# A change to a kernel

A Trainium2 kernel in raw Bass. Each change is traced through the code before it is run; then its result is given, and at the end why.

## The inputs

From the reference program:

~~~python
D_MODEL = 1024
BATCH = 1
SEQ = 256
DEPTH = 1
EPS = 1e-6
CONV_WIDTH = 4
N_BRANCHES = 3
GMLP_WIDTH = D_MODEL
GMLP_GROUPS = 8
GMLP_GROUP_DIM = GMLP_WIDTH // GMLP_GROUPS
GMLP_CHUNK = 128
LRU_WIDTH = D_MODEL
LRU_HEADS = 8
LRU_HEAD_DIM = LRU_WIDTH // LRU_HEADS
LRU_C = 8.0
SSD_WIDTH = D_MODEL
SSD_HEAD_DIM = 64
SSD_HEADS = SSD_WIDTH // SSD_HEAD_DIM
SSD_GROUPS = 4
SSD_HEADS_PER_GROUP = SSD_HEADS // SSD_GROUPS
SSD_STATE = 128
SSD_CHUNK = 128
SSD_CONV_DIM = SSD_WIDTH + 2 * SSD_GROUPS * SSD_STATE
MLP_HIDDEN = 4 * D_MODEL
GMLP_IN = 2 * GMLP_WIDTH
LRU_IN = 2 * LRU_WIDTH
SSD_IN = SSD_WIDTH + SSD_CONV_DIM + SSD_HEADS
GATE_IN = N_BRANCHES * D_MODEL
D_IN = GMLP_IN + LRU_IN + SSD_IN + GATE_IN
SPLIT_POINTS = (GMLP_IN,
                GMLP_IN + LRU_IN,
                GMLP_IN + LRU_IN + SSD_WIDTH,
                GMLP_IN + LRU_IN + SSD_WIDTH + SSD_CONV_DIM,
                GMLP_IN + LRU_IN + SSD_IN)
HEAD_DIM = 64
ATT_HEADS = 8
D_FF = 2816
def setup_inputs(seed=0):
    out = dict(first_inputs(seed))
    for name, value in second_inputs(seed + 1).items():
        if name != "x":
            out[name + "_2"] = value
    return out
def setup_inputs(seed=0):
    import zlib
    import numpy as np
    out = dict(_drawn_inputs(seed))
    spreads = {}
    factors = {'lru_b_r': 8.0,
     'lru_b_i': 6.653,
     'rwkv_w2_2': 2.798,
     'rwkv_k_k_2': 2.768,
     'rwkv_lnx_w_2': 3.679,
     'rwkv_lnx_b_2': 22.2,
     'ffn2_post_g_2': 3.543,
     'attn_out_g_2': 2.824,
     'rwkv_r_k_2': 2.892}
    for name, (base, spread) in spreads.items():
        noise = np.random.default_rng([zlib.crc32(name.encode()), seed]).standard_normal(out[name].shape)
        drawn = base * np.exp(spread * noise) if base else spread * noise
        out[name] = __import__('jax').numpy.asarray(drawn.astype(out[name].dtype))
    for name, factor in factors.items():
        out[name] = (out[name] * factor).astype(out[name].dtype)
    return out
~~~

## The kernel

This version passes the check below. Parts that the changes do not touch are left out, as marked.

~~~python
from contextlib import ExitStack
import numpy as np
import concourse.bass as bass
from concourse import mybir
F32 = mybir.dt.float32
F32R = mybir.dt.float32r
BF16 = mybir.dt.bfloat16
ALU = mybir.AluOpType
ACT = mybir.ActivationFunctionType
AX_X = mybir.AxisListType.X
P = 128
T = 256
# ... lines 13 to 17 left out
WRING = 6
# ... lines 19 to 24 left out
ATT_HEADS = 8
HD = 64
AB = 4
RC = 64
NRC = T // RC
# ... lines 30 to 49 left out
        self.name, self.dram, self.first, self.n = name, dram, first, n
        self.start, self.slot, self.operand, self.kt, self.lead = start, slot, operand, kt, lead
class Mixed:
    def __init__(self, name, operand, hidden, order):
        self.name, self.operand, self.hidden, self.order = name, operand, hidden, order
        self.tile, self.slot = {}, {}
# ... lines 56 to 61 left out
class Plan:
    def __init__(self):
        self.segs, self.mixed, self.tiles, self.rings, self.before = {}, {}, [], [], []
# ... lines 65 to 79 left out
    def seg(self, name, dram, first, n, operand, kt=KB, lead=0, by_token=False, order=None):
        self.segs[name] = Segment(name, dram, first, n, len(self.tiles), len(self.rings), operand, kt, lead)
# ... lines 82 to 85 left out
    def mix(self, name, operand, hidden, order, dram):
        m = self.mixed[name] = Mixed(name, operand, hidden, order)
        self.phase()
        for at_, (kind, j) in enumerate(order):
            m.tile[kind, j], m.slot[kind, j] = len(self.tiles), len(self.rings)
            source, index = dram(kind, j)
# ... lines 92 to 95 left out
    order = [("up", 0), ("up", 1)]
# ... lines 97 to 102 left out
    order = [(kind, j) for j in (0, 1) for kind in ("gate", "up")]
# ... lines 104 to 108 left out
def plan():
# ... lines 110 to 133 left out
    p.seg("out_2", "w_out_2", 0, 8, "y_mix", by_token=True)
# ... lines 135 to 143 left out
def stream_parts(p, i=0):
    return 4 * p + 2 * sum(q < p for q in RENEWED) + i + 2 * (p in RENEWED and i > 2)
def turned_parts(p, i=0):
    return 4 * p + sum(q < p for q in RENEWED) + i + (p in RENEWED)
# ... lines 148 to 164 left out
    def settle(self, back=0):
        self.eng.wait_ge(self.sem, self.n - back)
SMALL_EVENTS = (
# ... lines 168 to 171 left out
    "v_mm v_gelu v_mean v_sq v_var v_sqrt v_norm rs_turned gws mix_mm "
    "lru_conv ri_mm ri_sig gated_in lru_at lru_q lru_sqrt "
    "hid_t hid_hi acc_done tok_ev tok_sq tok_sd turned op_hi inv_h inv_wide mean_h h_root gains_in x_gained "
    "rope_in att_in masks_in padded us_in lora_in lora_mm lora_sig g_ev kk_norm kd_in "
    "l_ex decay_exp r_scaled wt_made bonus_in bonus_mm q_swap k_swap rope_ev "
    "vt_mm vt_ev s_mm s_red s_exp p_tr p_ev o_mm o_ev o_sq o_sqrt o_fin o_tr "
    "v_tok_mm v_tok_ev kka cb_made cbaq_made y_att_ev aq_mm z_ev nt_in bc_mm bc_ev half_mm "
    "tt_first u_mm u_ev t_ev tt_mm tt_ev bonus_ev y_taken "
    "x_mm x_ev sa_mm sa_ev yy_mm ss_mm ss_ev y_sq y_sqrt y_norm y_fm y_inner"
).split()
def allocate(nc, ctx):
    k = Kit()
    k.nc = nc
    def sb(name, shape, dtype=F32):
        return ctx.enter_context(nc.sbuf_tensor(name, shape, dtype))
    raw_at = -(-nc.sbuf_base // 32) * 32
    k.raw = sb("raw_ring", [P, WRING, TILE])
    k.wlo = nc.alloc_sbuf_tensor_at("weight_lo", [P, WRING, TILE], F32R, offset=raw_at)
    k.whi = sb("weight_hi", [P, WRING, TILE], F32R)
# ... lines 191 to 209 left out
    k.arena = sb("arena", [P, arena_floats + 6 * KB * T])
# ... lines 211 to 216 left out
    k.slots = [ctx.enter_context(nc.psum_tensor(f"product{i}", [P, 512], F32)) for i in range(RING)]
# ... lines 218 to 224 left out
    k.landed = [ctx.enter_context(nc.semaphore(f"landed{i}")) for i in range(WRING)]
    k.s = {name: ctx.enter_context(nc.semaphore(name)) for name in SMALL_EVENTS}
    k.plan = plan()
    k.segs, k.mixed = k.plan.segs, k.plan.mixed
# ... lines 229 to 231 left out
    k.before = k.plan.before
# ... lines 233 to 236 left out
    uses = {g.operand: g.start + g.n for g in k.segs.values()}
# ... lines 238 to 240 left out
    uses["hn"] = k.segs["gate_b"].start + 8
    uses["hn_mix"] = k.segs["att_v"].start + 4
# ... lines 243 to 313 left out
    k.en = region(17952, 8)
    k.kd = region(20000, 8)
    k.cb, k.aq = (k.arena[:, tail + at_:tail + at_ + 4096].rearrange("p (d c b w t) -> p d c b w t", d=2, c=NRC, b=AB, w=2)
# ... lines 317 to 334 left out
    k.xs, k.sa, k.st = units(0), units(512), units(2048)
# ... lines 336 to 342 left out
class Small:
    def __init__(self, k):
# ... lines 345 to 360 left out
        self.sp = s[:, 328:368]
# ... lines 362 to 382 left out
        self.h_inv = s[:, 600:602]
        self.h_invs = s[:, 600:604]
# ... lines 385 to 390 stand in the diff
            (k.tri[:], "tri"), (k.wdt[:], "w_dt"), (Small(k).dtb_alog, "dt_rows"))
    sp.dma_start(k.x[:, 0:4, :], a["x"][:, 0:4, :]).then_inc(k.s["x_in"], 16)
    for t, (dram, index, w) in enumerate(k.plan.tiles):
        slot = t % WRING
        if t == 1:
            sp.dma_start(k.x[:, 4:8, :], a["x"][:, 4:8, :]).then_inc(k.s["x_half"], 16)
        for what in range(2):
            if t == qk.start + 4 * what + 10:
                sp.wait_ge(k.s["evacuated"], qk.slot + 4 * what + 4)
                if what:
                    sp.wait_ge(k.s["bonus_in"], 1)
                x, swapped = k.by_sine[what], k.swapped[what]
                for to, from_ in ((0, 32), (32, 0), (64, 96), (96, 64)):
                    sp.dma_start(swapped[to:to + 32], x[from_:from_ + 32]).then_inc(k.s["k_swap" if what else "q_swap"], 16)
        if t >= WRING:
            sp.wait_ge(k.s["tiles_used"], t - WRING + 1)
# ... lines 407 to 413 stand in the diff
        sp.dma_start(out[:, m, cols], k.x_tok[:, m, cols]).then_inc(k.s["x_in"], 16)
    sp.wait_ge(k.s["x_in"], 96)
def gpsimd_program(k, pool):
    def low_parts(first, last):
        for t in range(first, last):
            slot, w = t % WRING, k.widths[t]
            pool.wait_ge(k.s["hi_ready"], t + 1)
            for part in (slice(0, w // 2), slice(w // 2, w)):
                last = k.nc.gpsimd.tensor_tensor(k.wlo[:, slot, part], k.raw[:, slot, part],
                                                 k.whi[:, slot, part].bitcast(F32), ALU.subtract)
            last.then_inc(k.s["lo_ready"], 1)
    before_rwkv = k.segs["out_2"].start
    pool.wait_ge(k.s["op_ready"], KB)
    low_parts(1, before_rwkv)
# ... lines 428 to 434 stand in the diff
        k.nc.gpsimd.tensor_tensor(b_, chunks(k.ia[:, 4 * d:4 * d + 4, :]), chunks(k.en[:, 4 * d:4 * d + 4, :]),
                                  ALU.mult).then_inc(k.s["cb_made"], 1)
    pool.wait_ge(k.s["rope_ev"], 3)
    def first_inverse(j):
        if j >= 2:
            pool.wait_ge(k.s["u_mm"], 10 * (j // 2 - 1) + 9 + j % 2)
        for d in (1, 0):
            rows = slice(HD * d, HD * d + HD)
            pool.wait_ge(k.s["z_ev"], 4 * j + 4 - 2 * d)
            k.nc.gpsimd.tensor_tensor(k.nt[j % 2][rows], k.z4[j][rows, d, :, :, 0, :].rearrange("p h b t -> p (h b) t"),
                                      k.stack[rows].unsqueeze(1).to_broadcast([HD, 8, RC]), ALU.add).then_inc(k.s["nt_in"], 1)
            pool.wait_ge(k.s["nt_in"], 2 * j + 2 - d)
# ... lines 447 to 449 left out
    pool.wait_ge(k.s["cb_made"], 2)
    first_inverse(0)
    first_inverse(1)
    ahead = before_rwkv + 5
    low_parts(before_rwkv, ahead)
    pool.wait_ge(k.s["lo_ready"], ahead)
    first_inverse(2)
    first_inverse(3)
    low_parts(ahead, k.total)
def block_product(k, ps, slot, op, b, blocks):
    n = slice(b * P, (b + 1) * P)
# ... lines 461 to 464 left out
def leading(k, pe, t0, n0, op, kt):
    pe.wait_ge(k.s["lo_ready"], t0 + LEAD)
    for b in range(kt):
        pe.wait_ge(k.s["op_ready"], op.base + b + 1)
        for i in range(LEAD):
            last = block_product(k, k.product[n0 + i][:, 0:T], (t0 + i) % WRING, op, b, kt)
            if b == kt - 1:
                last.then_inc(k.s["tiles_used"], 1)
def tile_product(k, pe, t, n, op, kt, first=False):
# ... lines 474 to 476 left out
    for b in range(kt):
        if first:
            pe.wait_ge(k.s["op_ready"], op.base + b + 1)
        last = block_product(k, k.product[n][:, 0:T], t % WRING, op, b, kt)
    last.then_inc(k.s["tiles_used"], 1)
def high_products(k, slot, op, ps, b):
    weights, mm = slice(b * P, (b + 1) * P), k.nc.tensor.matmul
# ... lines 484 to 511 left out
def dense(k, pe, name, after=None, ahead=None):
    seg = k.segs[name]
# ... lines 514 to 528 left out
def token_product(k, pe, t, op, j, n, order, ready=None):
    mm, slot, b = k.nc.tensor.matmul, t % WRING, j % KB
    pe.wait_ge(k.s["lo_ready"], t + 1)
    if ready is None:
        pe.wait_ge(k.s["op_ready"], op.base + j + 1)
    else:
        pe.wait_ge(k.s["y_inner"], ready)
    for m, half in order:
        tok = slice(m * P, (m + 1) * P)
        hi, lo = op.hi[:, b, tok], op.lo[:, b, tok]
        ps, cols = k.bank[2 * m + half][:], slice(512 * half, 512 * half + 512)
        mm(ps, hi, k.whi[:, slot, cols], start=j == 0, stop=False)
        mm(ps, lo, k.whi[:, slot, cols], start=False, stop=False)
        last = mm(ps, hi, k.wlo[:, slot, cols], start=False, stop=j == n - 1)
        if j == n - 1 and (m, half) != (1, 1):
            last.then_inc(k.s["acc_done"], 1)
    if order[-1] == (1, 1):
        last.then_inc(k.s["tiles_used"], 1)
# ... lines 547 to 577 left out
def tensor_program(k, pe):
# ... lines 579 to 611 left out
        slot = (seg.start + b) % WRING
# ... lines 613 to 628 left out
    for two in (BY_TOKENS[0:2], BY_TOKENS[2:4]):
# ... lines 630 to 639 left out
    def cb(ch):
# ... lines 641 to 694 left out
    dense(k, pe, "u", after=ssd_inputs, ahead=v_taken)
# ... lines 696 to 761 left out
        elif i in (3, 5):
# ... lines 763 to 771 left out
        mm(k.bank[2 + b % 2][:, T:512], k.wi[:, b, :], k.xb[:, b, :], start=True, stop=True).then_inc(s["ri_mm"], 1)
    dense(k, pe, "gate_a", after=recurrent_gates)
    dense(k, pe, "branch_a")
# ... lines 775 to 783 stand in the diff
            token_product(k, pe, seg.start + b, k.made[seg.operand], b, seg.n, order)
        last_rows(seg.start + seg.n - 2, k.made[seg.operand], seg.n, order)
# ... lines 786 to 793 left out
    def mixed(name, order, scale_behind=None):
        m = k.mixed[name]
        op, hid = k.made[m.operand], k.made[m.hidden]
        n = sum(kind == "down" for kind, _ in m.order)
        first = m.order[0]
        leading(k, pe, m.tile[first], m.slot[first], op, KB)
        for kind, j in m.order[LEAD:]:
            t, slot = m.tile[kind, j], m.slot[kind, j]
            if kind == "down":
                if j == 0:
                    pe.wait_ge(s["evacuated"], m.slot[first] + LEAD)
                if j < n - 2:
                    token_product(k, pe, t, hid, j, n, order)
# ... lines 807 to 818 left out
    turn_stream(k, pe, FFN1_P, k.segs["rwkv_in"].slot, True)
# ... lines 820 to 826 left out
    both_rows = (slice(0, HD), slice(HD, P))
    def by_head(out, lhs, rhs, start=True, stop=True):
        for rows in (slice(0, HD), slice(HD, P)):
            last = mm(out[rows], lhs[rows], rhs[rows], start=start, stop=stop)
        return last
    def behind_rwkv(i):
        if i == LEAD:
            stream_scale(True)
        if i == 6:
            pe.wait_ge(s["rope_in"], 48)
            pe.wait_ge(s["lora_in"], 1)
            pe.wait_ge(s["evacuated"], k.segs["rwkv_in"].slot + LEAD)
            lora(0, k.us[:, 12, :], 0, both_rows).then_inc(s["lora_mm"], 1)
        if i == 9:
            pe.wait_ge(s["lora_sig"], 8)
            pe.wait_ge(s["evacuated"], k.segs["rwkv_in"].slot + 2)
# ... lines 843 to 845 left out
    def behind_qk(i):
        if i == 0:
# ... lines 848 to 852 left out
            for ch in range(NCH):
                for b in range(AB):
                    last = mm(k.bank[0][:, 8 * ch + 2 * b:8 * ch + 2 * b + 2], k.kk_sq[:, b, ch * P:(ch + 1) * P],
                              k.blk[:, ::HD], start=True, stop=True)
            last.then_inc(s["kk_norm"], 1)
        if i == 2:
            pe.wait_ge(s["lora_in"], 2)
            lora(2, k.us[:, 14, :], 2, (slice(0, P),)).then_inc(s["lora_mm"], 1)
# ... lines 861 to 869 left out
        if i == 7:
# ... lines 871 to 875 left out
            last.then_inc(s["bonus_mm"], 1)
    dense(k, pe, "qk", after=behind_qk)
    def values_by_token(i):
        seg, op = k.segs["att_v"], k.made["hn_mix"]
        t = seg.start + i
        slot = t % WRING
        pe.wait_ge(s["lo_ready"], t + 1)
        if i == 0:
            pe.wait_ge(s["evacuated"], k.segs["qk"].slot + 6)
# ... lines 885 to 898 left out
    def scores(n):
        if n:
            pe.wait_ge(s["s_red"], 2 * n)
            pe.wait_ge(s["bc_ev"], 3)
# ... lines 903 to 912 left out
    def turned_probabilities(h):
        pe.wait_ge(s["s_exp"], h + 1)
        if h:
            pe.wait_ge(s["o_ev"], h)
# ... lines 917 to 931 left out
    def attention(p):
# ... lines 933 to 936 left out
        else:
            if h < ATT_HEADS:
# ... lines 939 to 942 left out
            if 2 <= h < ATT_HEADS + 2:
                weighted_values(h - 2)
    def attention_by_feature():
        pe.wait_ge(s["o_fin"], 1)
        pe.wait_ge(s["bc_ev"], 6)
        for b in range(AB):
            chunks = k.turn_bank[b // 2][:, (b % 2) * T:(b % 2 + 1) * T].rearrange("p (c t) -> p c t", c=NRC)
# ... lines 950 to 953 left out
    half = lambda n: slice(HD * n, HD * n + HD)
    chunk = lambda d, j: NRC - 1 - j if d else j
# ... lines 956 to 962 left out
    SPARE_BANKS = (k.bank[2], k.slots[1])
    def chunk_products(j, d, banks):
        c_ = chunk(d, j)
        for b in range(AB):
            for h in range(2):
                last = mm(banks[h][:, b * P:(b + 1) * P], k.cb[half(h), d, c_, b].rearrange("p w t -> p (w t)"),
                          k.aq[half(h), d, c_, b].rearrange("p w t -> p (w t)"), start=True, stop=True)
        last.then_inc(s["aq_mm"], 1)
    def keys_by_token(j, banks):
        for d in range(2):
            for b in range(AB):
                last = k.nc.tensor.transpose(banks[d][:, b * P:(b + 1) * P],
                                             k.cb[:, d, chunk(d, j), b].rearrange("p w t -> p (w t)"), k.ident[:])
        last.then_inc(s["bc_mm"], 1)
    def values_window(n):
        bank = k.slots[1]
        pe.wait_ge(s["bc_ev"], 4)
        if n:
            pe.wait_ge(s["v_tok_ev"], n)
# ... lines 982 to 989 left out
        last.then_inc(s["v_tok_mm"], 1)
# ... lines 991 to 994 left out
    def level_left(j, level):
        pe.wait_ge(s["t_ev"], nth(j, level, 5))
        if level == 1:
            pe.wait_ge(s["z_ev"], (8, 8, 12, 14)[j])
            pe.wait_ge(s["bc_ev"], 2)
        per_unit(LANES[j % 2][1], k.nt[j % 2], k.tc[j % 2]).then_inc(s["u_mm"], 1)
    def level_both(j, level):
        pe.wait_ge(s["u_ev"], nth(j, level, 5))
        if level == 1:
            pe.wait_ge(s["tt_first"], j + 1)
        else:
            pe.wait_ge(s["tt_ev"], nth(j, level - 1, 5))
        per_unit(LANES[j % 2][0], k.uc[j % 2], k.ttc[j]).then_inc(s["tt_mm"], 1)
    blocks = [0]
    def block_end(last):
        blocks[0] += 1
        last.then_inc(s["half_mm"], 1)
        return blocks[0]
    def product(bank, out, u, lhs, rows, rhs, start=False, stop=False):
        return mm(column(bank, u)[half(out)], lhs, rhs, start=start, stop=stop, skip_group_check=True)
    y_block = [0]
# ... lines 1016 to 1025 stand in the diff
                for d in range(2):
                    r = half(1 - d)
                    last = product(x, d, 4 * h + b, z[r, d, h, b, 0, :], r, values_of(j, d)[r, b, h, :],
                                   start=h + b == 0, stop=j == 0 and h == 1 and b == AB - 1)
        if j == 0:
            last.then_inc(s["x_mm"], 1)
        else:
            for b in range(AB):
                for d in range(2):
# ... lines 1035 to 1040 stand in the diff
                last = product(y, d, 4 * d + b, z[r, d, d, b, 1, :], r, values_of(j, d)[r, b, d, :], start=b == 0)
        y_block[0] = block_end(last)
        if j:
            pe.wait_ge(s["half_mm"], x_block)
            for b in range(AB):
                for d in range(2):
                    r = half(d)
                    last = product(x, d, 4 * d + b, aq[r, d, chunk(d, j), b, 0, :], r, st[r, 4 * d + b, :], stop=b == AB - 1)
            last.then_inc(s["x_mm"], 1)
        pe.wait_ge(s["half_mm"], y_block[0])
        for b in range(AB):
            for d in range(2):
                r = half(1 - d)
                last = product(y, 1 - d, 4 * d + b, z[r, d, 1 - d, b, 1, :], r, values_of(j, d)[r, b, 1 - d, :])
        if j:
            for d in range(2):
                for b in range(AB):
                    for h in range(2):
                        r = half(h)
                        last = product(y, h, 4 * d + b, aq[r, d, chunk(d, j), b, 1, :], r, st[r, 4 * d + b, :])
        y_block[0] = block_end(last)
    def solve(j):
        pe.wait_ge(s["x_ev"], j + 1)
        pe.wait_ge(s["tt_ev"], nth(j, 5, 5))
        per_unit(k.chain_bank, k.ttc[j], k.xs).then_inc(s["sa_mm"], 1)
    def to_state(j):
        pe.wait_ge(s["sa_ev"], j + 1)
        state, y, z, sa = k.chain_bank, k.y_bank, k.z4[j], k.sa
        if j + 1 < NRC:
            tok = k.tok[j]
            for b in range(AB):
                for d in range(2):
                    r = half(1 - d)
                    product(state, d, 4 * d + b, tok[r, d, b, d, :], r, values_of(j, d)[r, b, d, :], start=b == 0)
            for b in range(AB):
                for d in range(2):
                    r = half(d)
                    last = product(state, 1 - d, 4 * d + b, tok[r, d, b, 1 - d, :], r, sa[r, 4 * (1 - d) + b, :])
            s_block = block_end(last)
        pe.wait_ge(s["half_mm"], y_block[0])
        for b in range(AB):
            for d in range(2):
                r = half(d)
                last = product(y, 1 - d, 4 * d + b, z[r, d, 1 - d, b, 1, :], r, sa[r, 4 * (1 - d) + b, :])
        y_block[0] = block_end(last)
        if j + 1 < NRC:
            pe.wait_ge(s["half_mm"], s_block)
            for b in range(AB):
                for d in range(2):
                    r = half(1 - d)
                    product(state, 1 - d, 4 * d + b, tok[r, d, b, 1 - d, :], r, values_of(j, d)[r, b, 1 - d, :])
            for b in range(AB):
                for d in range(2):
                    r = half(d)
                    last = product(state, d, 4 * d + b, tok[r, d, b, d, :], r, sa[r, 4 * d + b, :], stop=b == AB - 1)
            last.then_inc(s["ss_mm"], 1)
        pe.wait_ge(s["half_mm"], y_block[0])
        for b in range(AB):
            for d in range(2):
                r = half(d)
                last = product(y, d, 4 * d + b, z[r, d, d, b, 1, :], r, sa[r, 4 * d + b, :], stop=b == AB - 1)
        last.then_inc(s["yy_mm"], 1)
    pe.wait_ge(s["evacuated"], k.segs["qk"].slot + 8)
    attention(0)
    pe.wait_ge(s["cbaq_made"], 3)
    pe.wait_ge(s["cb_made"], 1)
    chunk_products(0, 1, LANES[0])
    pe.wait_ge(s["cb_made"], 2)
    chunk_products(0, 0, LANES[1])
    pe.wait_ge(s["s_red"], 2)
    chunk_products(1, 1, SPARE_BANKS)
    attention(3)
    pe.wait_ge(s["z_ev"], 2)
    chunk_products(1, 0, LANES[0])
    pe.wait_ge(s["z_ev"], 4)
    keys_by_token(0, LANES[1])
    weighted_values(0)
# ... lines 1118 to 1129 stand in the diff
        level_left(0, level)
        level_left(1, level)
        attention(4 + 2 * level)
        if level < 5:
            values_window(level - 1)
        level_both(0, level)
        attention(5 + 2 * level)
        if level == 5:
            pe.wait_ge(s["s_red"], ATT_HEADS)
            pe.wait_ge(s["v_tok_ev"], 4)
            chunk_products(2, 1, SPARE_BANKS)
        level_both(1, level)
    pe.wait_ge(s["tt_ev"], nth(0, 5, 5))
    chunk_products(2, 0, LANES[0])
    attention(16)
    pe.wait_ge(s["tt_ev"], nth(1, 5, 5))
    chunk_products(3, 1, LANES[1])
    attention(17)
# ... lines 1148 to 1153 stand in the diff
    def half_row(n):
        if n == 0:
            pe.wait_ge(s["tt_ev"], nth(2, 5, 5))
# ... lines 1157 to 1160 left out
        token_product(k, pe, out_2.start + j, k.made["y_mix"], j, out_2.n, BY_TOKENS[2 * (n % 2):2 * (n % 2) + 2])
    def inner_tokens(j):
        token_product(k, pe, out_2.start + j, k.made["y_mix"], j, out_2.n, BY_TOKENS[0:2], j - AB + 1 + (j - AB + 1) % 2)
    def outer_tokens(j, half):
        token_product(k, pe, out_2.start + j, k.made["y_mix"], j, out_2.n, BY_TOKENS[2 + half:3 + half])
    def feature_major(n):
        pe.wait_ge(s["y_norm"], n + 1)
        for b in range(AB):
            for i, c_ in enumerate(((1, 2), (0, 3))[n]):
# ... lines 1170 to 1192 stand in the diff
    half_row(2)
    to_state(2)
    half_row(3)
    from_state(3)
    solve(3)
    half_row(4)
    feature_major(0)
    to_state(3)
# ... lines 1201 to 1207 left out
    for half in range(2):
        for j in range(AB, out_2.n):
# ... lines 1210 to 1212 left out
def vector_evacuate(k, v, name, write, first=0, last=None):
    seg = k.segs[name]
# ... lines 1215 to 1219 left out
def vector_to_scalar(k, v, name, first=0, last=None):
# ... lines 1221 to 1227 left out
def make_operand(k, v, steps, name, first, src, scalar=None):
# ... lines 1229 to 1262 left out
def gated_sum(k, v, steps, gate, first=False):
# ... lines 1264 to 1267 left out
            k.nc.vector.tensor_tensor(m, product, g, ALU.mult).then_inc(k.s["evacuated"], 1)
# ... lines 1269 to 1271 left out
            k.nc.vector.tensor_tensor(m, product, m, ALU.add).then_inc(k.s["evacuated"], 1)
    return write
def merged_sum(k, v, steps, gate):
    op = k.made["merged"]
    v.wait_ge(k.s["tiles_used"], op.free)
    def write(i, t, j, q, product):
# ... lines 1278 to 1282 left out
        by_chunk = lambda x: x.rearrange("p (c t) -> p c t", c=NRC)
# ... lines 1284 to 1292 left out
        v.sem_inc(k.s["evacuated"], 1)
        v.sem_inc(k.s["op_ready"], 1)
    return write
def vector_program(k, v):
    s, c, nv = k.s, Small(k), k.nc.vector
    st = Steps(v, s["step_v"])
# ... lines 1299 to 1331 left out
            k.nc.vector.tensor_tensor(o, product, k.rs[:], ALU.mult).then_inc(s["evacuated"], 1)
# ... lines 1333 to 1496 left out
    def halves(name, first, bank):
# ... lines 1498 to 1500 left out
        two = bank[:].rearrange("p (b t) -> p b t", b=2)
# ... lines 1502 to 1504 left out
        nv.tensor_tensor(lo, two, hi.bitcast(F32), ALU.subtract).then_inc(s["op_ready"], 2)
    def mixed_values(n):
        v.wait_ge(s["mix_mm"], n + 1)
        two, bank = slice(2 * n, 2 * n + 2), k.bank[n % 2]
# ... lines 1509 to 1533 left out
    def lru(half, step):
        blocks = [slice(4 * half + 2 * n, 4 * half + 2 * n + 2) for n in range(2)]
        banks = k.bank[2 * half:2 * half + 2]
# ... lines 1537 to 1668 left out
    def renew(p, row):
# ... lines 1670 to 1676 left out
        for i, (m, half) in enumerate(BY_TOKENS):
# ... lines 1678 to 1684 left out
            else:
# ... lines 1686 to 1688 left out
                weighted(1, slice(768, 1024)).then_inc(s["tok_ev"], 1)
# ... lines 1690 to 1709 left out
                nv.tensor_tensor(k.pre[:, ring, :], k.product[n][:, 0:T], k.rs[:], ALU.mult).then_inc(s["evacuated"], 1)
# ... lines 1711 to 1742 left out
            nv.tensor_tensor(o, product, k.rs[:], ALU.mult).then_inc(s["evacuated"], 1)
        return write
    first = k.segs["rwkv_in"].slot
# ... lines 1746 to 1780 left out
    def directed_keys(d):
        v.wait_ge(s["kd_in"], d + 1)
        shifted(15)
        d4 = slice(4 * d, 4 * d + 4)
        st.do(nv.tensor_tensor(k.kd[:, d4, :], k.kd[:, d4, :], k.us[:, 4:8, :], ALU.mult))
    def kk_and_a():
        st.settle()
        v.wait_ge(s["kk_norm"], 8)
        for d in range(2):
            for n in range(2):
                two = wide(k.ia[:, 4 * d + 2 * n:4 * d + 2 * n + 2, :])
                st.do(nv.scalar_tensor_tensor(two, two, -1.0, k.bank[n][:], ALU.mult, ALU.mult))
        st.settle()
        v.sem_inc(s["kka"], 1)
    def bonus():
        st.settle()
        st.do(nv.tensor_tensor(k.bonus[:], k.kd[:, 0:4, :], k.kd[:, 4:8, :], ALU.add))
# ... lines 1798 to 1802 left out
    def bonus_values():
        v.wait_ge(s["bonus_mm"], 1)
        v.wait_ge(s["k_swap"], 64)
        for n in range(2):
            nv.tensor_tensor(k.bv[:, 2 * n:2 * n + 2, :], k.bank[2 + n][:].rearrange("p (b t) -> p b t", b=2),
                             k.us[:, 8 + 2 * n:10 + 2 * n, :], ALU.mult).then_inc(s["bonus_ev"], 1)
    by_chunk = lambda x: x.rearrange("p b (c t) -> p b c t", c=NRC)
    of_block = lambda x, d, w: x[:, d, :, :, w, :].rearrange("p c b t -> p b c t")
    wt = sm[:, 176:208].rearrange("p (u j) -> p u j", u=8)
    def decayed_keys():
# ... lines 1813 to 1815 left out
        for d in range(2):
            for n in range(2):
                two = slice(4 * d + 2 * n, 4 * d + 2 * n + 2)
                last = nv.tensor_tensor(of_block(k.aq, d, 0)[:, 2 * n:2 * n + 2],
                                        by_chunk(k.bank[n][:].rearrange("p (b t) -> p b t", b=2)),
                                        by_chunk(k.lx[:, two, :]), ALU.mult)
        last.then_inc(s["kk_norm"], 1)
    def decayed_queries():
        v.wait_ge(s["decay_exp"], 3)
        for d in range(2):
            st.do(nv.tensor_tensor(of_block(k.aq, d, 1), by_chunk(k.us[:, 0:4, :]),
                                   by_chunk(k.lc[:, 4 * d:4 * d + 4, :]), ALU.mult))
        v.wait_ge(s["wt_made"], 2)
# ... lines 1829 to 1840 stand in the diff
        st.do(nv.tensor_tensor(k.qk[:, i, :], product, k.pre[:, 0, :], ALU.mult))
        nv.tensor_tensor(k.by_sine[what][:, b, :], product, k.pre[:, 1, :], ALU.mult).then_inc(s["evacuated"], 1)
    def rope(what, first, n):
        blocks = slice(first, first + n)
# ... lines 1845 to 1851 left out
    for i, b in enumerate(RWKV_ORDER):
        seg = k.segs["rwkv_in"]
# ... lines 1854 to 1866 left out
    for i in range(12):
        if i < 8:
            vector_evacuate(k, v, "qk", rotated_in_part, i, i + 1)
        if i == 1:
            norm_columns()
# ... lines 1872 to 1877 stand in the diff
            bonus()
        elif i == 5:
            kk_applied()
            kk_and_a()
# ... lines 1882 to 1893 stand in the diff
        v.wait_ge(s["s_mm"], h + 1)
        if h >= 2:
            v.wait_ge(s["p_tr"], h - 1)
        for it in range(NCH):
            row = slice(it * T, it * T + T)
            last = nv.tensor_tensor_reduce(k.att_s[:, h % 2, row], k.score_banks[h % 2][:, row], k.att_mask[:, it, :],
                                           -(HD ** -0.5), HIGHEST, ALU.add, ALU.min,
                                           sm[:, 80 + 2 * h + it:81 + 2 * h + it])
        last.then_inc(s["s_red"], 1)
    def attention_out(h):
# ... lines 1904 to 1908 left out
        nv.tensor_tensor(k.att_o[:, :, h * 64:(h + 1) * 64], k.prob_bank[:, 0:P].rearrange("p (i q) -> p i q", i=2),
                         den.unsqueeze(2).to_broadcast([P, 2, 64]), ALU.mult).then_inc(s["o_ev"], 1)
    def attention(p):
        h = p // 2
        if h < ATT_HEADS:
            attention_scores(h)
        if 2 <= h < ATT_HEADS + 2:
            attention_out(h - 2)
    squares = k.att_p.rearrange("p a b -> p (a b)")
    def attention_squares():
        v.wait_ge(s["o_ev"], ATT_HEADS)
# ... lines 1920 to 1930 left out
    def attention_lows():
        op = k.made["y_mix"]
        for b in range(AB):
            v.wait_ge(s["y_att_ev"], 2 * (b // 2) + 2)
# ... lines 1935 to 1940 left out
    SPARE_BANKS = (k.bank[2], k.slots[1])
    flat = lambda x: x.rearrange("p u t -> p (u t)")
    def chunk_products(j, d, banks):
        v.wait_ge(s["aq_mm"], 2 * j + 2 - d)
        for h in range(2):
            nv.tensor_tensor(k.z4[j][:, d, h].rearrange("p b w t -> p b (w t)"), banks[h][:].rearrange("p (b n) -> p b n", b=AB),
                             k.edges[:, d:d + 1, :].to_broadcast([P, AB, P]), ALU.mult).then_inc(s["z_ev"], 1)
    def first_turned(j):
        v.wait_ge(s["tt_first"], j + 1)
        nv.transpose(flat(k.tc[j % 2]), flat(k.ttc[j])).then_inc(s["t_ev"], 1)
    def nth(j, level, levels):
        return 2 * levels * (j // 2) + 2 * (level - 1) + j % 2 + 1
    def level_left(j, level):
        v.wait_ge(s["u_mm"], nth(j, level, 5))
        nv.tensor_tensor(k.uc[j % 2], units(LANES[j % 2][1]), k.levels[:, level:level + 1, :].to_broadcast([P, 8, RC]),
                         ALU.mult).then_inc(s["u_ev"], 1)
# ... lines 1957 to 1959 left out
    def new_state(j):
        v.wait_ge(s["ss_mm"], j + 1)
        w = wt[:, :, j].unsqueeze(2).to_broadcast([P, 8, RC])
        if j:
            st.do(nv.tensor_tensor(k.st, units(k.chain_bank), k.st, ALU.add))
            st.settle()
            nv.tensor_tensor(k.st, k.st, w, ALU.mult).then_inc(s["ss_ev"], 1)
        else:
            nv.tensor_tensor(k.st, units(k.chain_bank), w, ALU.mult).then_inc(s["ss_ev"], 1)
    def outputs(j):
        v.wait_ge(s["yy_mm"], j + 1)
        y = by_way(units(k.y_bank))
        o = (k.ytok[:, 0:4:3], k.ytok[:, 1:3], k.ytok[:, 2:0:-1], k.ytok[:, 3::-3])[j]
        if j < NRC // 2:
            nv.tensor_copy(o, y).then_inc(s["y_taken"], 1)
        else:
            v.wait_ge(s["y_taken"], NRC // 2)
            nv.tensor_tensor(o, y, o, ALU.add).then_inc(s["y_taken"], 1)
    def y_norm(n, stage):
# ... lines 1979 to 1983 left out
        if stage == 0:
            st.do(nv.tensor_reduce(mean, y, AX_X, ALU.add))
            st.settle()
            st.do(nv.tensor_scalar(mean, mean, 1.0 / HD, None, ALU.mult))
# ... lines 1988 to 2008 left out
    def rwkv_outputs(n, b, between=None):
        op, two = k.made["y_mix"], slice(b, b + 2)
        mine = lambda x: (x[:, :, RC:3 * RC].rearrange("p b (c t) -> p b c t", c=2) if n == 0 else
                          x.rearrange("p b (c t) -> p b c t", c=NRC)[:, :, 0:4:3, :])
# ... lines 2013 to 2015 left out
        st.do(nv.tensor_tensor(y, y, mine(k.gout[:, two, :]), ALU.mult))
        st.settle()
        st.do(nv.tensor_tensor(y, y, mine(k.bv[:, two, :]), ALU.add))
# ... lines 2019 to 2029 left out
    chunk_products(0, 1, LANES[0])
    chunk_products(0, 0, LANES[1])
    chunk_products(1, 1, SPARE_BANKS)
# ... lines 2033 to 2042 stand in the diff
    for level in range(2, 6):
        level_left(0, level)
        level_left(1, level)
        attention(4 + 2 * level)
        if level < 5:
            turned(0, level)
            turned(1, level)
    chunk_products(2, 1, SPARE_BANKS)
# ... lines 2051 to 2068 stand in the diff
        if level == 1:
            attention_squares()
        elif level == 2:
# ... lines 2072 to 2079 stand in the diff
    v.wait_ge(s["y_taken"], 3)
    for stage in range(4):
        y_norm(0, stage)
    rwkv_outputs(0, 0)
    outputs(3)
    v.wait_ge(s["y_taken"], 4)
# ... lines 2086 to 2096 left out
    ffn("ffn2")
    renew(FFN2_P, k.gain_rows[3])
def high_part(k, act, t):
# ... lines 2100 to 2106 stand in the diff
    last = seg.n if last is None else last
    for i, j, q in tiles(last - first):
        high_part(k, act, seg.start + first + i)
# ... lines 2110 to 2124 left out
def scalar_program(k, act, a):
    s, c, na = k.s, Small(k), k.nc.scalar
    st = Steps(act, s["step_a"])
# ... lines 2128 to 2136 left out
    def first_high(t):
        act.wait_ge(k.landed[t], 16)
        f(k.whi[:, t, :], k.raw[:, t, :], ACT.Copy).then_inc(s["hi_ready"], 1)
# ... lines 2140 to 2143 left out
    act.wait_ge(k.landed[0], 16)
    f(k.whi[:, 0, 0:512], k.raw[:, 0, 0:512], ACT.Copy).then_inc(s["first_hi"], 1)
    f(k.whi[:, 0, 512:1024], k.raw[:, 0, 512:1024], ACT.Copy).then_inc(s["hi_ready"], 1)
# ... lines 2147 to 2155 left out
    for t in range(3, WRING - 1):
# ... lines 2157 to 2168 left out
    def silu(p):
        act.wait_ge(s["conv_done"], p + 1)
        two = slice(2 * p, 2 * p + 2)
        f(k.xc[:, two, :], k.xc[:, two, :], ACT.Silu).then_inc(s["ssd_silu"], 1)
# ... lines 2173 to 2186 left out
    def v_gelu(i):
# ... lines 2188 to 2190 left out
        else:
            act.wait_ge(s["tiles_used"], k.segs["v"].start + KB)
# ... lines 2193 to 2258 left out
    act.wait_ge(s["evacuated"], k.segs["u"].slot + 8)
    u_gelu(7)(7, 0, 0)
    gt_gelu = lambda n: scalar_function(k, act, "gt", ACT.Gelu_apprx_tanh, k.gt, None, n)
    for i in range(2):
        act.wait_ge(s["evacuated"], k.segs["gt"].slot + i + 1)
# ... lines 2264 to 2266 left out
    def lru_taps(n):
        if n >= 2:
            act.wait_ge(s["lru_conv"], n - 1)
        act.wait_ge(s["evacuated"], k.segs["xb"].slot + 8)
# ... lines 2271 to 2447 left out
    first = k.segs["rwkv_in"].slot
# ... lines 2449 to 2488 left out
    for i in range(12):
# ... lines 2490 to 2493 left out
        if i == 0:
            act.wait_ge(s["l_ex"], 1)
            f(k.en, k.lc, ACT.Exp, scale=rate).then_inc(s["decay_exp"], 1)
# ... lines 2497 to 2504 left out
        elif i == 2:
            act.wait_ge(s["kk_norm"], 5)
            f(k.kk_wide.rearrange("p n (h q) -> p (n h) q", q=HD),
              sm[:, 240:256].unsqueeze(2).to_broadcast([P, 16, HD]), ACT.Copy).then_inc(s["kk_norm"], 1)
# ... lines 2509 to 2515 left out
        elif i == 4:
# ... lines 2517 to 2519 left out
            for d, at_end in ((0, RC - 1), (1, 0)):
                ends = k.lc[:, 4 * d:4 * d + 4, :].rearrange("p b (c t) -> p b c t", c=NRC)[:, :, :, at_end]
                f(wt[:, 4 * d:4 * d + 4, :], ends[:, :, ::-1] if d else ends, ACT.Copy).then_inc(s["wt_made"], 1)
    values = k.segs["att_v"]
# ... lines 2524 to 2543 left out
    def attention(p):
        h = p // 2
        if p % 2:
            if 1 <= h <= ATT_HEADS:
                probabilities(h - 1)
        elif h < ATT_HEADS:
            attention_exp(h)
    def attention_root():
        act.wait_ge(s["o_sq"], 1)
        f(sm[:, 144:160], sm[:, 128:144], ACT.Sqrt, bias=k.eps[:, 0:1], scale=1.0 / HD).then_inc(s["o_sqrt"], 1)
    def attention_highs():
        op = k.made["y_mix"]
        act.wait_ge(s["o_tr"], 1)
        for b in range(AB):
            f(op.hi[:, b, :], k.turn_bank[b // 2][:, (b % 2) * T:(b % 2 + 1) * T], ACT.Copy,
              scale=col(k, "attn_out_g_2", b)).then_inc(s["y_att_ev"], 1)
    def y_root(n):
        c0 = 256 + 32 * n
        act.wait_ge(s["y_sq"], n + 1)
        f(sm[:, c0 + 16:c0 + 24], sm[:, c0 + 8:c0 + 16], ACT.Sqrt, bias=k.eps[:, 1:2],
          scale=1.0 / HD).then_inc(s["y_sqrt"], 1)
# ... lines 2565 to 2570 left out
    def keys_by_token(j, banks):
        act.wait_ge(s["bc_mm"], j + 1)
        for d in range(2):
            f(k.tok[j][:, d].rearrange("p b h n -> p (b h n)"), banks[d][:], ACT.Copy).then_inc(s["bc_ev"], 1)
    def values_window(n):
        act.wait_ge(s["v_tok_mm"], n + 1)
        f(k.vtok[n].rearrange("p b h v -> p (b h v)"), k.slots[1][:], ACT.Copy).then_inc(s["v_tok_ev"], 1)
    def right_side(j):
        act.wait_ge(s["x_mm"], j + 1)
        f(k.xs, units(k.chain_bank), ACT.Copy).then_inc(s["x_ev"], 1)
    def solution(j):
        act.wait_ge(s["sa_mm"], j + 1)
        f(k.sa, units(k.chain_bank), ACT.Copy).then_inc(s["sa_ev"], 1)
# ... lines 2584 to 2595 left out
    for level in range(2, 6):
        attention(4 + 2 * level)
        if level < 5:
            values_window(level - 1)
        inverse(0, level)
# ... lines 2601 to 2608 stand in the diff
            ahead[level]()
        inverse(2, level)
        inverse(3, level)
        if level in behind:
            behind[level]()
    scalar_segment(k, act, "out_2", None, 0, 1)
    right_side(2)
    solution(2)
    scalar_segment(k, act, "out_2", None, 1, 2)
    right_side(3)
    y_root(0)
    solution(3)
    scalar_segment(k, act, "out_2", None, 2, 3)
    act.wait_ge(s["y_taken"], 2)
    act.dma_start(k.arena[:, 12336:12336 + 2 * D], a["gain_rows"][:, 2 * D:4 * D]).then_inc(s["gains_in"], 16)
    y_root(1)
    scalar_segment(k, act, "out_2", None, 3, KB - AFTER)
    sums_norm(MIX_P, k.segs["out_2"].start + KB, 1.0, k.eps[:, 0:1])
    highs_of_turned(MIX_P, "hn_ffn2", lambda b: col(k, "ffn2_pre_g_2", b),
                    lambda: scalar_segment(k, act, "out_2", None, KB - AFTER, KB - AFTER + 1))
    scalar_segment(k, act, "out_2", None, KB - AFTER + 1, KB - AFTER + 2)
    stream_norm(MIX_P)
    scalar_segment(k, act, "out_2", None, KB - AFTER + 2, KB)
    ffn("ffn2")
    sums_norm(FFN2_P, end_of("ffn2"), 4.0, c.eps4)
def second_constants():
    p, t = np.arange(P), np.arange(T)
    half = HD // 2
    inv = (np.float32(10000.0) ** (-np.arange(0, HD, 2, dtype=np.float32) / np.float32(HD))).astype(np.float32)
    ang = (t.astype(np.float32)[None, :] * inv[p % half][:, None]).astype(np.float32)
    sign = np.where(p % HD < half, 1.0, -1.0).astype(np.float32)[:, None]
    i, j = t[:, None], t[None, :]
    count = sum(((i - j) % d == 0) & (np.abs(i - j) <= w // 2) for w, d in ((128, 1), (512, 4), (2048, 16)))
# ... lines 2642 to 2645 left out
        before = (s < r) if d == 0 else (s > r)
# ... lines 2647 to 2649 left out
    masks = np.concatenate(edges + [np.concatenate(two, axis=0) for two in zip(*levels)], axis=1).astype(np.float32)
    return {
        "rope_cos": np.cos(ang), "rope_sin": np.sin(ang) * sign,
        "att_mask": logs.reshape(NCH, P, T).transpose(1, 0, 2) * HD ** 0.5,
# ... lines 2654 to 2657 left out
def build_program(nc, a, out):
    with ExitStack() as ctx:
# ... lines 2660 to 2662 left out
        def _(sp):
            sync_program(k, sp, a, out)
# ... lines 2665 to 2742 left out
~~~

## The check

Each version is built for the chip and then run in the instruction-level simulator with its race detector on. The run must end, and the outputs must be finite and agree with the reference within bounds. A version can fail by a data race, a semaphore race, a deadlock, NaN or inf, wrong values, a read of memory that it has not written, or a refusal by the build. The simulator fills memory that was never written with NaN and refuses most reads of bytes that still belong to an earlier tile.

## Change 1, to the kernel above

~~~diff
--- before.py
+++ after.py
@@ -385,6 +385,11 @@
         self.x_inv = s[:, 602:604]
         self.x_ss = s[:, 604:608]
         self.warm = s[:, 608:609]
+def in_halves(k, t):
+    first = k.segs["out_2"].start + WRING
+    return first <= t < first + 2
+def landings(k, t):
+    return sum(32 if in_halves(k, u) else 16 for u in range(t % WRING, t + 1, WRING))
 def sync_program(k, sp, a, out):
     qk = k.segs["qk"]
     late = ((k.gws, "gmlp_w"), (k.bs, "gmlp_b"), (k.blk[:], "blk"), (k.stack[:], "stack"), (k.ident[:], "ident"),
@@ -407,7 +412,12 @@
         if WRING < t <= WRING + len(late):
             dst, name = late[t - WRING - 1]
             sp.dma_start(dst, a[name]).then_inc(k.s["late_in"], 16)
-        sp.dma_start(k.raw[:, slot, 0:w], a[dram][index, :, 0:w]).then_inc(k.landed[slot], 16)
+        if in_halves(k, t):
+            sp.dma_start(k.raw[0:HD, slot, 0:w], a[dram][index, 0:HD, 0:w]).then_inc(k.landed[slot], 16)
+            sp.wait_ge(k.s["sa_mm"], NRC // 2 + 1 + t - k.segs["out_2"].start - WRING)
+            sp.dma_start(k.raw[HD:P, slot, 0:w], a[dram][index, HD:P, 0:w]).then_inc(k.landed[slot], 16)
+        else:
+            sp.dma_start(k.raw[:, slot, 0:w], a[dram][index, :, 0:w]).then_inc(k.landed[slot], 16)
     for i, (m, half) in enumerate(BY_TOKENS):
         cols = slice(512 * half, 512 * half + 512)
         sp.wait_ge(k.s["tok_ev"], stream_parts(FFN2_P, i + 1))
@@ -428,7 +438,6 @@
     pool.wait_ge(k.s["kka"], 1)
     pool.wait_ge(k.s["decay_exp"], 1)
     pool.wait_ge(k.s["bonus_mm"], 1)
-    pool.wait_ge(k.s["cbaq_made"], 1)
     chunks = lambda x: x.rearrange("p b (c t) -> p b c t", c=NRC)
     for d in (1, 0):
         b_ = k.cb[:, d, :, :, d, :].rearrange("p c b t -> p b c t")
@@ -775,9 +784,9 @@
     dense(k, pe, "gate_b")
     dense(k, pe, "branch_b")
     def last_rows(t, op, n, order):
-        for two in (order[0:2], order[2:4]):
+        for banks in (order[0:2], order[2:3], order[3:4]):
             for i in range(2):
-                token_product(k, pe, t + i, op, n - 2 + i, n, two)
+                token_product(k, pe, t + i, op, n - 2 + i, n, banks)
     def token_major(name, order):
         seg = k.segs[name]
         for b in range(seg.n - 2):
@@ -1016,10 +1025,8 @@
     def from_state(j):
         if j:
             pe.wait_ge(s["ss_ev"], j)
-            pe.wait_ge(s["y_taken"], j)
         else:
             pe.wait_ge(s["s_red"], ATT_HEADS)
-            pe.wait_ge(s["o_ev"], ATT_HEADS)
         x, y, z, aq, st = k.chain_bank, k.y_bank, k.z4[j], k.aq, k.st
         for h in range(2):
             for b in range(AB):
@@ -1035,6 +1042,10 @@
                     h, r = 1 - d, half(1 - d)
                     last = product(x, d, 4 * h + b, aq[r, d, chunk(d, j), b, 0, :], r, st[r, 4 * d + b, :])
             x_block = block_end(last)
+        if j:
+            pe.wait_ge(s["y_taken"], j)
+        else:
+            pe.wait_ge(s["o_ev"], ATT_HEADS)
         for b in range(AB):
             for d in range(2):
                 r = half(1 - d)
@@ -1118,12 +1129,12 @@
     pe.wait_ge(s["z_ev"], 6)
     keys_by_token(1, SPARE_BANKS)
     attention(5)
+    level_left(0, 1)
     scores(1)
-    level_left(0, 1)
     values_window(0)
+    level_both(0, 1)
     attention(6)
     level_left(1, 1)
-    level_both(0, 1)
     attention(7)
     level_both(1, 1)
     for level in range(2, 6):
@@ -1148,6 +1159,8 @@
     pe.wait_ge(s["z_ev"], 10)
     chunk_products(3, 0, SPARE_BANKS)
     attention(18)
+    level_left(2, 1)
+    from_state(0)
     pe.wait_ge(s["z_ev"], 16)
     keys_by_token(2, SPARE_BANKS)
     out_2 = k.segs["out_2"]
@@ -1170,23 +1183,23 @@
                 last = by_head(k.slots[n][:, b * P + i * RC:b * P + (i + 1) * RC], k.ytok[:, c_, b, :], k.stack[:])
         last.then_inc(s["y_fm"], 1)
     for level in range(1, 6):
-        level_left(2, level)
+        if level > 1:
+            level_left(2, level)
         level_left(3, level)
         if level == 1:
-            from_state(0)
+            solve(0)
         elif level == 2:
-            solve(0)
+            to_state(0)
         elif level == 3:
-            to_state(0)
+            from_state(1)
         elif level == 4:
-            from_state(1)
+            solve(1)
             attention_by_feature()
         else:
-            solve(1)
+            to_state(1)
         level_both(2, level)
         level_both(3, level)
     half_row(0)
-    to_state(1)
     half_row(1)
     from_state(2)
     solve(2)
@@ -1829,12 +1842,14 @@
         v.wait_ge(s["kk_norm"], 9)
         st.settle()
         v.sem_inc(s["cbaq_made"], 1)
-    def grown_keys():
+    def grown_keys(d):
+        st.settle()
         v.wait_ge(s["decay_exp"], 1)
-        for d in range(2):
-            four = slice(4 * d, 4 * d + 4)
-            nv.tensor_tensor(of_block(k.cb, d, 1 - d), by_chunk(k.kd[:, four, :]), by_chunk(k.en[:, four, :]),
-                             ALU.mult).then_inc(s["cbaq_made"], 1)
+        if d:
+            v.wait_ge(s["bonus_mm"], 1)
+        four = slice(4 * d, 4 * d + 4)
+        nv.tensor_tensor(of_block(k.cb, d, 1 - d), by_chunk(k.kd[:, four, :]), by_chunk(k.en[:, four, :]),
+                         ALU.mult).then_inc(s["cbaq_made"], 1)
     bc = lambda x, n: x.unsqueeze(1).to_broadcast([P, n, x.shape[-1]])
     def rotated_in_part(i, t, j, q, product):
         what, b = i // 4, i % 4
@@ -1872,6 +1887,7 @@
             kk_floor()
             directed_keys(0)
         elif i == 2:
+            grown_keys(0)
             kk_inverse()
             directed_keys(1)
         elif i == 3:
@@ -1882,12 +1898,11 @@
         elif i == 7:
             decayed_keys()
             decayed_queries()
-        elif i == 8:
-            bonus_values()
         elif i == 9:
             rope(0, 0, 4)
+            grown_keys(1)
+            bonus_values()
             rope(1, 0, 2)
-            grown_keys()
     rope(1, 2, 2)
     v.wait_ge(s["att_in"], 16)
     def attention_scores(h):
@@ -2033,10 +2048,10 @@
     chunk_products(1, 0, LANES[0])
     attention_out(0)
     first_turned(0)
+    level_left(0, 1)
     attention_scores(2)
-    level_left(0, 1)
+    first_turned(1)
     attention(6)
-    first_turned(1)
     level_left(1, 1)
     turned(0, 1)
     turned(1, 1)
@@ -2051,18 +2066,21 @@
     chunk_products(2, 0, LANES[0])
     attention(16)
     chunk_products(3, 1, LANES[1])
+    first_turned(2)
+    chunk_products(3, 0, SPARE_BANKS)
     attention(18)
-    chunk_products(3, 0, SPARE_BANKS)
-    first_turned(2)
-    first_turned(3)
     for level in range(1, 6):
         level_left(2, level)
+        if level == 1:
+            first_turned(3)
         level_left(3, level)
-        if level == 3:
+        if level == 2:
             new_state(0)
             outputs(0)
         elif level == 5:
             attention_lows()
+            new_state(1)
+            outputs(1)
         if level < 5:
             turned(2, level)
             turned(3, level)
@@ -2072,8 +2090,6 @@
             attention_sums()
         elif level == 3:
             attention_norm()
-    new_state(1)
-    outputs(1)
     gains()
     new_state(2)
     outputs(2)
@@ -2100,7 +2116,7 @@
     t += WRING - 1
     if t < k.total:
         slot, w = t % WRING, k.widths[t]
-        act.wait_ge(k.landed[slot], 16 * (t // WRING + 1))
+        act.wait_ge(k.landed[slot], landings(k, t))
         k.nc.scalar.activation(k.whi[:, slot, 0:w], k.raw[:, slot, 0:w], ACT.Copy).then_inc(k.s["hi_ready"], 1)
 def scalar_segment(k, act, name, work=None, first=0, last=None):
     seg = k.segs[name]
@@ -2601,8 +2617,9 @@
         attention(5 + 2 * level)
         inverse(1, level)
     attention(17)
+    right_side(0)
     keys_by_token(2, (k.bank[2], k.slots[1]))
-    ahead = {1: lambda: right_side(0), 2: lambda: solution(0), 4: lambda: right_side(1), 5: lambda: solution(1)}
+    ahead = {1: lambda: solution(0), 3: lambda: right_side(1), 4: lambda: solution(1)}
     behind = {2: attention_root, 4: attention_highs}
     for level in range(1, 6):
         if level in ahead:
~~~

### Trace

**Step 1, the hunks in order.**
- `in_halves`, `landings`: two tiles, `out_2.start+6` and `+7`, land as two DMAs on `landed[slot]`. This touches `raw`, `sa_mm`, and the `high_part` count.
- gpsimd: drops `cbaq_made >= 1` before the writes to `k.cb`.
- `last_rows`: order split 2+1+1. Touches `bank`, `acc_done`, `tiles_used`.
- `from_state`: the `y_taken`/`o_ev` wait moves behind the x products.
- PE: level 1 of lanes 0 and 1 is reordered. `level_left(2,1)` and `from_state(0)` come before `keys_by_token(2)`, and the chain runs one level earlier.
- Vector: `grown_keys(d)` is split to i==2 and i==9. `bonus_values` moves to i==9. `first_turned`, `new_state` and `outputs` move.
- Scalar: `right_side(0)` comes earlier and the `ahead` table shifts.

**Step 2, halved loads.** Let S = `out_2.start`. For t=S+6, sync waits `tiles_used >= S+1`, loads rows 0:64, then waits `sa_mm >= 2+1+0 = 3`. For t=S+7 it waits `sa_mm >= 4`. Can these waits close a cycle? PE issues half_row(0), half_row(1) (tile S), from_state(2), solve(2), which makes sa_mm 3. half_row(2) and (3) use tile S+1, half_row(4) tile S+2. None needs S+6 before solve(3). Scalar's `scalar_segment(...,0,1)` converts S+5. Its segment (1,2) converts S+6 after `solution(2)`, which already waited `sa_mm >= 3`. Segment (2,3) converts S+7 after `solution(3)`, sa_mm 4. The pool did tiles below S+5 and both early inverses before it can stand at S+6. No cycle.

**Step 3, the counts.** Two DMAs share one semaphore, and the Trainium skill's DMA page warns that a partial count says nothing. `landings` sums 16 per earlier tile of the slot and 32 for the halved one, so `high_part` waits for the full sum of everything issued. Later tiles of those slots carry the extra 16 too. The next DMA into the slot stands behind `tiles_used`, which follows the conversion. The halves are 0:64 and 64:128, in bounds. `first_high` uses t below 6, unaffected.

**Step 4, last_rows.** With order[3] = (1,1), the single-bank call has `order[-1] == (1, 1)` and increments `tiles_used` for i=0 and i=1, once each. order[2:3] increments only `acc_done` at j=n-1. So `acc_done` still gets three and `tiles_used` two, each in the same order. Each bank still sees row n-2 before n-1, with `stop` last.

**Step 5, cbaq_made.** Old sequence: decayed queries 1, grown keys 2 and 3. New: grown(0) 1, decayed 2, grown(1) 3. The printed PE wait is 3, so it is a full total. Inputs: `directed_keys(0)` at i==1 uses `st.do`, and `grown_keys` starts with `st.settle()`, which closes the same-engine read of `kd`. `en` is covered by `decay_exp >= 1`, incremented by scalar at i==0 after `l_ex`. The line that raises `l_ex` is left out. For d=1, `directed_keys(1)` at i==2 is settled too.

**Step 6, bytes under cb.** Does an older tenant of `k.cb` still live? Writes to the d=1 half now come after `bonus_mm` on both engines. The d=0 half is written by vector at i==2 without it; pool writes both halves after `bonus_mm`. What shares those bytes (for instance `bonus`, `kk_sq`) is in the left-out region lines. Not settled by the print; the unequal waits fit a tenant in the d=1 half only. Pool writes w=d and vector w=1-d, so they are disjoint.

**Step 7, bonus_values.** It waits `bonus_mm` and `k_swap >= 64`. Sync sends the k swap after `evacuated` for qk 8 and `bonus_in`, both from before i==9. `rope(0,0,4)` ahead of it concerns the q side. No loop is visible.

**Step 8, lanes 0 and 1 at level 1.** PE: level_left(0,1) needs t_ev 1, z_ev 8, bc_ev 2. Vector gives t_ev 1 after attention_out(0), whose product weighted_values(0) PE issued earlier. Vector level_left(0,1) waits u_mm 1, now before PE scores(1). attention_scores(2) waits s_mm 3, from scores(1). level_both(0,1) needs u_ev 1 and tt_first 1, both available. first_turned(1) needs tt_first 2 from pool, which needs z_ev 8 only. PE level_left(1,1) needs t_ev 2, before vector's attention(6). u_mm stays lane 0 then lane 1. Scalar's order here is left out, but its tt_mm order is unchanged.

**Step 9, from_state(0) early.** level_left(2,1) needs t_ev nth(2,1,5) = 11 and z_ev 12. Vector issues first_turned(2) after chunk_products(2,0) and (3,1). Pool needs u_mm 9 and z_ev 10/12, all met. Vector then does chunk_products(3,0) with aq_mm 8, which PE issues before attention(18). from_state(0) writes `chain_bank` under s_red 8, then `y_bank` under o_ev 8. Vector reaches attention_out(7) after (3,0), without needing anything later of PE. Scalar's right_side(0) precedes keys_by_token(2), as on PE. x_mm now rises before the o_ev wait. Does `xs` overwrite something attention reads? PE issued weighted_values(7) earlier and matmuls complete in order, so PE's reads are over.

**Step 10, the chain against the levels.**
- Level 1: solve(0), x_ev 1; scalar solution(0) before inverse(2,1), PE solve before level_both(2,1). first_turned(3) follows vector's level_left(2,1), and PE level_left(3,1) needs t_ev 12 after issuing level_left(2,1).
- Level 2: to_state(0), sa_ev 1; vector new_state(0), outputs(0).
- Level 3: from_state(1), ss_ev 1, y_taken 1; scalar right_side(1).
- Level 4: solve(1); attention_by_feature needs o_fin, from vector at level 3, and bc_ev 6.
- Level 5: to_state(1); vector attention_lows waits for scalar's highs after level 4, then new_state(1). Scalar has nothing ahead.

Each wait is met by earlier-issued work. new_state(0) now writes `st` before attention_sums instead of after it. Whether `st` (units 2048) shares bytes with `att_p` is left out.

**Step 11, from_state for j >= 1.** x products touch only `chain_bank`, `z4`, `aq`, `st`. new_state(j-1), the last reader of the chain bank, raises ss_ev j, still waited first. `y_bank`'s first write, with start at b=0, stands behind `y_taken >= j`. Read-modify order inside is held by `half_mm`, whose numbers `block_end` counts as issued; moving to_state(1) before half_row(0) keeps that order.

**Step 12, weighing.** No printed line gives a cycle, a short count or an unguarded bank. The residue is aliasing of `cb` d=0 at i==2 and of `st` at level 2. The riskiest new access is the first y product of from_state(0), closed by `pe.wait_ge(s["o_ev"], ATT_HEADS)` placed just before it. The forecast is that the version passes, with a data race in the arena as the chief alternative.

Verdict before the run: it passes the check (chance of passing: 77 in 100).

### Result

The version passed the check. It also gave the right result on a Trainium2 chip.

## Why change 1 passed

A near version failed with a data race:

~~~text
RaceCondition: Single-core race (core 0)
READ(arena) without proper synchronization with prior op WRITE(arena) which is DVE instruction #673, but this READ is only synchronized with DVE instructions through #666.
Prior Instruction I-5254 : DVE TensorTensor wait:S[evacuated]>=187 out=[dt.float32@arena_set+20000:[[34880, 128], [1, 1024]]] in=[dt.float32@arena_set+20000:[[34880, 128], [1, 1024]], dt.float32@arena_set+1024:[[34880, 128], [1, 1024]]] op=AluOpType.mult  update:S[step_v]++1
[cut]
~~~

From that version to this one:

~~~diff
--- before.py
+++ after.py
@@ -176,5 +176,5 @@
     "l_ex decay_exp r_scaled wt_made bonus_in bonus_mm q_swap k_swap rope_ev "
     "vt_mm vt_ev s_mm s_red s_exp p_tr p_ev o_mm o_ev o_sq o_sqrt o_fin o_tr "
-    "v_tok_mm v_tok_ev kka cb_made cbaq_made y_att_ev half_landed aq_mm z_ev nt_in bc_mm bc_ev half_mm "
+    "v_tok_mm v_tok_ev kka cb_made cbaq_made y_att_ev aq_mm z_ev nt_in bc_mm bc_ev half_mm "
     "tt_first u_mm u_ev t_ev tt_mm tt_ev bonus_ev y_taken "
     "x_mm x_ev sa_mm sa_ev yy_mm ss_mm ss_ev y_sq y_sqrt y_norm y_fm y_inner"
@@ -386,4 +386,9 @@
         self.x_ss = s[:, 604:608]
         self.warm = s[:, 608:609]
+def in_halves(k, t):
+    first = k.segs["out_2"].start + WRING
+    return first <= t < first + 2
+def landings(k, t):
+    return sum(32 if in_halves(k, u) else 16 for u in range(t % WRING, t + 1, WRING))
 def sync_program(k, sp, a, out):
     qk = k.segs["qk"]
@@ -408,8 +413,7 @@
             dst, name = late[t - WRING - 1]
             sp.dma_start(dst, a[name]).then_inc(k.s["late_in"], 16)
-        late_half = t - k.segs["out_2"].start - WRING
-        if late_half in (0, 1):
-            sp.dma_start(k.raw[0:HD, slot, 0:w], a[dram][index, 0:HD, 0:w]).then_inc(k.s["half_landed"], 16)
-            sp.wait_ge(k.s["sa_mm"], NRC // 2 + 1 + late_half)
+        if in_halves(k, t):
+            sp.dma_start(k.raw[0:HD, slot, 0:w], a[dram][index, 0:HD, 0:w]).then_inc(k.landed[slot], 16)
+            sp.wait_ge(k.s["sa_mm"], NRC // 2 + 1 + t - k.segs["out_2"].start - WRING)
             sp.dma_start(k.raw[HD:P, slot, 0:w], a[dram][index, HD:P, 0:w]).then_inc(k.landed[slot], 16)
         else:
@@ -1840,4 +1844,5 @@
         v.sem_inc(s["cbaq_made"], 1)
     def grown_keys(d):
+        st.settle()
         v.wait_ge(s["decay_exp"], 1)
         if d:
@@ -2112,8 +2117,5 @@
     if t < k.total:
         slot, w = t % WRING, k.widths[t]
-        act.wait_ge(k.landed[slot], 16 * (t // WRING + 1))
-        late_half = t - k.segs["out_2"].start - WRING
-        if late_half in (0, 1):
-            act.wait_ge(k.s["half_landed"], 16 * (late_half + 1))
+        act.wait_ge(k.landed[slot], landings(k, t))
         k.nc.scalar.activation(k.whi[:, slot, 0:w], k.raw[:, slot, 0:w], ACT.Copy).then_inc(k.s["hi_ready"], 1)
 def scalar_segment(k, act, name, work=None, first=0, last=None):
~~~

The place most likely to break is `grown_keys(0)`, which the change moves up from `i == 9` to `i == 2`. One pass earlier, `directed_keys(0)` writes the first half of `k.kd` with `st.do(nv.tensor_tensor(k.kd[:, d4, :], k.kd[:, d4, :], k.us[:, 4:8, :], ALU.mult))`. `grown_keys(0)` then reads those bytes on the same engine. The new `st.settle()` at its head makes the Vector engine wait for `step_v` before the read.

The near version lacked that line. Its message names the write: TensorTensor mult, `update:S[step_v]++1`, output at arena+20000, 1024 elements. That is `k.kd = region(20000, 8)`, blocks 0 to 3 of 256 columns. The second input at +1024 fits `us[:, 4:8]`. The write is DVE #673, while the read was synchronized only through #666. The message is cut before the reader; `grown_keys(0)` is the likely one. Its `decay_exp` wait concerns `en`, not `kd`.

In the kernel before the change the call stood at `i == 9`, after the settles of `bonus()` and `kk_and_a()`.

The rule comes from the message and from the Trainium skill's VectorE page: program order does not make a same-engine read after write safe. That page also says one intervening DVE op removed the stale read, so harm from the near version on a chip is unclear; not run.

The trace in hindsight. The forecast was right. Step 5 decided it: it closed the early `kd` read with `st.settle()`, though step 12 named the `o_ev` wait as the riskiest place instead. Step 8 is false in "needs z_ev 8 only": `first_inverse(1)` also waits `z_ev` 6 and `nt_in` 3 and 4. Step 11 is false in "x products touch only `chain_bank`, `z4`, `aq`, `st`": they also read `values_of(j, d)`. Steps 4, 6, 8 and 10 rest partly on left-out lines: the order of the banks, the region map, scalar's level 1, and the place of `st`. The pass settles for the simulator the aliasing doubts about `cb` at `i == 2` and `st` at level 2; the chip result was also right.

To carry over. When a Vector step is moved closer to the Vector step that writes its input, check that a completion wait such as `st.settle()` still stands between them, since a wait on a semaphore whose increment does not follow that write, such as `decay_exp` here, does not cover it.
